# A change to a kernel

A Trainium2 kernel in Tile. Each change is traced through the code before it is run; then its result is given, and at the end why.

## The inputs

From the reference program:

~~~python
D_MODEL = 2048
BATCH = 1
SEQ = 256
DEPTH = 2
CHUNK = 64
N_MEM = 256
EPS = 1e-6
HG_HEADS = 4
HG_DK = 128
HG_DV = 128
HG_QK = HG_HEADS * HG_DK
HG_W = HG_HEADS * HG_DV
RET_HEADS = 4
RET_DK = 128
RET_DV = 128
RET_QK = RET_HEADS * RET_DK
RET_W = RET_HEADS * RET_DV
ROPE_BASE = 10000.0
SSM_HEADS = 16
SSM_HEADDIM = 64
SSM_W = SSM_HEADS * SSM_HEADDIM
SSM_STATE = 128
SSM_GROUPS = 4
SSM_HPG = SSM_HEADS // SSM_GROUPS
SSM_CONV = 4
SSM_CONV_CH = SSM_W + 2 * SSM_GROUPS * SSM_STATE
MIX_W = HG_W + RET_W + SSM_W
MIX_SPLITS = (HG_QK, HG_QK, HG_W, HG_W, RET_QK, RET_QK, RET_W, RET_W, SSM_W, SSM_CONV_CH, SSM_HEADS)
IN_COLS = 2 * HG_QK + 2 * HG_W + 2 * RET_QK + 2 * RET_W + SSM_W + SSM_CONV_CH + SSM_HEADS
XA_HEADS = 4
XA_HEADDIM = 128
XA_W = XA_HEADS * XA_HEADDIM
FFN_DIM = 5632
FFN_CONV = 3
kernel_name = 'hybrid_hgrn2_retnet_mamba2_stream_encoder'
~~~

The reference program's inputs, by name, type and shape:

~~~text
x: float32 [1, 256, 2048]
mem: float32 [1, 256, 2048]
w_in: float32 [2, 2048, 7184]
w_out: float32 [2, 2048, 2048]
hg_lb_logits: float32 [2, 512]
hg_norm: float32 [2, 512]
ret_norm: float32 [2, 512]
ssm_conv_w: float32 [2, 4, 2048]
ssm_conv_b: float32 [2, 2048]
ssm_dt_bias: float32 [2, 16]
ssm_A_log: float32 [2, 16]
ssm_D: float32 [2, 16]
ssm_norm: float32 [2, 1024]
norm_mix: float32 [2, 2048]
norm_xattn: float32 [2, 2048]
norm_mem: float32 [2, 2048]
xa_wq: float32 [2, 2048, 512]
xa_wkv: float32 [2, 2048, 1024]
xa_wo: float32 [2, 512, 2048]
norm_ffn: float32 [2, 2048]
ffn_w_up: float32 [2, 2048, 11264]
ffn_conv_w: float32 [2, 3, 11264]
ffn_conv_b: float32 [2, 11264]
ffn_w_down: float32 [2, 5632, 2048]
norm_final: float32 [2048]
~~~

## The kernel

This version passes the check below. Parts that the changes do not touch are left out, as marked.

~~~python
import numpy as np
import concourse.bass as bass
from concourse import mybir
F32 = mybir.dt.float32
F32R = mybir.dt.float32r
U8 = mybir.dt.uint8
AF = mybir.ActivationFunctionType
ALU = mybir.AluOpType
AX = mybir.AxisListType
P = 128
T = 256
D = 2048
KD = D // P
DEPTH = 2
NL = DEPTH
HEADS = 4
GROUPS = 4
FF = 5632
NPAIR = FF // P
HALF = NPAIR // 2
EPS = 1e-6
SCALE = 128 ** -0.5
def _blk(c0):
    return slice(c0, c0 + P)
def _steps_a(w, jobs, kgroups):
    out = []
    for gi, kg in enumerate(kgroups):
        for job, cols in jobs:
            out.append(dict(kind="A", w=w, tiles=[
                (job, cols, kt, gi == 0 and kt == kg[0], gi == len(kgroups) - 1 and kt == kg[-1]) for kt in kg]))
    return out
def _wave(w, jobs, kts):
    return [dict(kind="A", w=w, tiles=[(job, cols, kt, kt == kts[0], kt == kts[-1]) for job, cols in jobs for kt in kts[i:i + 2]])
            for i in range(0, len(kts), 2)]
def _steps_b(w, job, cols, per):
    return [dict(kind="B", w=w, job=job, cols=cols, width=len(cols), kts=list(range(k, k + per)),
                 first=k == 0, last=k + per == KD) for k in range(0, KD, per)]
K16 = [list(range(8)), list(range(8, 16))]
def layer_plan():
    s = []
    hf = [(("hf", i), _blk(512 + i * P)) for i in range(4)]
    hq = [(("hq", i), _blk(i * P)) for i in range(4)]
    hg = [(("hg", i), _blk(1536 + i * P)) for i in range(4)]
    s += _wave("w_in", hf, list(range(KD)))
    for j in hq:
        s += _steps_a("w_in", [j], K16)
# ... lines 47 to 62 left out
    wo = [(("out", i), _blk(i * P)) for i in range(16)]
    kg = [list(range(4)) + list(range(8, 12)), list(range(12, 16)) + list(range(4, 8))]
    s += _wave("w_out", wo[:4], kg[0] + kg[1])
    for j in wo[4:]:
        s += _steps_a("w_out", [j], kg)
    q = [(("q", i), _blk(i * P)) for i in range(4)]
    s += _wave("xa_wq", q, list(range(KD)))
    for i in range(4):
        s += _steps_a("xa_wkv", [(("k", i), _blk(i * P))], K16)
    for h in range(2):
        s += _steps_b("xa_wkv", ("v", h), np.r_[512 + 256 * h:768 + 256 * h], 4)
    s += _wave("xa_wo", [(("wo", b), _blk(b * P)) for b in range(4)], list(range(4)))
    for b0 in range(4, 16, 2):
        s.append(dict(kind="A", w="xa_wo", tiles=[(("wo", b), _blk(b * P), kt, kt == 0, kt == 3)
                                                  for b in (b0, b0 + 1) for kt in range(4)]))
    for half in range(2):
        gu = [((n, i), _blk(c + i * P)) for i in range(half * HALF, (half + 1) * HALF) for n, c in (("g", 0), ("u", FF))]
        if half == 0:
            s += _wave("ffn_w_up", gu[:4], list(range(KD)))
            gu = gu[4:]
        for j in gu:
            s += _steps_a("ffn_w_up", [j], K16)
        o = half * HALF
        kg = [list(range(o, o + 8)), list(range(o + 8, o + 15)), list(range(o + 15, o + 22))]
        dn = [(("dn", half, b), _blk(b * P)) for b in range(16)]
        s += _wave("ffn_w_down", dn[:4], list(range(o, o + HALF)))
        for j in dn[4:]:
            s += _steps_a("ffn_w_down", [j], kg)
    return s
def step_len(st):
    if st["kind"] == "A":
        return P * len(st["tiles"])
    if st["kind"] == "B":
        return st["width"] * len(st["kts"])
    raise ValueError(st["kind"])
GROUP_MAX = 1056
NWARM = 14
def group_steps(plan):
    groups, cur, n = [], [], 0
    for st in plan:
        ln = step_len(st)
        if cur and (n + ln > GROUP_MAX or len(cur) == 1):
            groups.append(cur)
            cur, n = [], 0
        cur.append(st)
        n += ln
    groups.append(cur)
    off = 0
    out = []
    for g in groups:
        out.append((off, g))
        off += P * sum(step_len(st) for st in g)
    return out, off
def stream_layout(weights, l):
    groups, total = group_steps(layer_plan())
    out = np.empty(total, np.float32)
    for off, g in groups:
        ws = g
        n = sum(step_len(st) for st in ws)
        v = out[off:off + P * n].reshape(P, n)
        c = 0
        for st in ws:
            w = weights[st["w"]][l]
            if st["kind"] == "A":
                for _, cols, kt, _, _ in st["tiles"]:
                    v[:, c:c + P] = w[kt * P:(kt + 1) * P, cols]
                    c += P
            else:
                for kt in st["kts"]:
                    v[:, c:c + st["width"]] = w[kt * P:(kt + 1) * P, st["cols"]]
                    c += st["width"]
    return out
_PAR = [("norm_mix", 16), ("norm_xattn", 16), ("norm_mem", 16), ("norm_ffn", 16), ("hg_norm", 4), ("ret_norm", 4),
        ("ssm_norm", 8), ("scw", 64), ("scb", 16), ("ssd", 8), ("fcw", 3 * 88), ("fcb", 88), ("lb", 4),
        ("dtb", 16), ("alog", 16)]
PCOL = {}
# ... lines 139 to 142 left out
PLAYER = _n
NPAR = DEPTH * PLAYER + 16
def par_layout(a):
    out = np.empty((P, NPAR), np.float32)
    def chan(v):
        return v.reshape(-1, P).T
    for l in range(DEPTH):
        def put(key, v):
            o = l * PLAYER + PCOL[key]
            out[:, o:o + v.shape[1]] = v
        for k in ("norm_mix", "norm_xattn", "norm_mem", "norm_ffn", "hg_norm", "ret_norm", "ssm_norm"):
            put(k, chan(a[k][l]))
        put("scw", np.concatenate([chan(a["ssm_conv_w"][l][j]) for j in range(4)], 1))
        put("scb", chan(a["ssm_conv_b"][l]))
        put("ssd", chan(np.repeat(a["ssm_D"][l], 64)))
        put("fcw", np.concatenate([chan(a["ffn_conv_w"][l][j]) for j in range(3)], 1))
        put("fcb", chan(a["ffn_conv_b"][l]))
        put("lb", chan(a["hg_lb_logits"][l]))
        put("dtb", np.broadcast_to(a["ssm_dt_bias"][l][None, :], (P, 16)))
        put("alog", np.broadcast_to(a["ssm_A_log"][l][None, :], (P, 16)))
    out[:, DEPTH * PLAYER:] = chan(a["norm_final"])
    return out
CID, CONE, CTRI, NCON = 0, 128, 256, 384
def con_layout():
    f = np.float32
    out = np.empty((P, NCON), f)
    i = np.arange(P)
    out[:, CID:CID + P] = np.eye(P)
    out[:, CONE:CONE + P] = 1.0
    out[:, CTRI:CTRI + P] = i[:, None] <= i[None, :]
    inv = f(10000.0) ** (-np.arange(64, dtype=f) / f(64))
    ang = np.arange(T, dtype=f)[:, None] * inv[None, :]
    rot = np.empty((P, 2, T), f)
    rot[:, 0] = np.tile(np.cos(ang).T, (2, 1))
    rot[:, 1] = np.concatenate([-np.sin(ang).T, np.sin(ang).T], 0)
    dec = np.empty((P, HEADS, T), f)
    t = np.arange(T)[None, :] - i[:, None]
    for h in range(HEADS):
        g = np.log1p(-(2.0 ** (-5.0 - h)))
        dec[:, h] = np.where(t >= 0, np.exp(np.maximum(t, 0) * g) * SCALE, 0.0)
    masks = np.zeros((P, 7, P), f)
    masks[:, 0, :] = np.eye(P)
    for n in range(6):
        h = 1 << n
        masks[:, n + 1, :] = ((i[:, None] // (2 * h) == i[None, :] // (2 * h))
                              & (i[:, None] // h % 2 == 0) & (i[None, :] // h % 2 == 1))
    return out, masks, rot, dec
def build(tc, ws, xT, memT, par, con, masks, rot, dec, outT):
    nc = tc.nc
    act, dve, pe, gp = nc.scalar, nc.vector, nc.tensor, nc.gpsimd
    pc = tc.alloc_tile_pool(name="const", bufs=1)
    pw = tc.alloc_tile_pool(name="weights", bufs=1)
    pp = tc.alloc_tile_pool(name="pages", bufs=1)
    pt = tc.alloc_tile_pool(name="temps", bufs=1)
    ps_pool = tc.alloc_tile_pool(name="psum", bufs=1, space=bass.MemoryType.PSUM)
    pd = tc.alloc_tile_pool(name="dram", bufs=1, space=bass.MemoryType.DRAM)
    CDS = [pd.tile([GROUPS, 4, 2, P], F32, name=f"CD{i}") for i in range(DEPTH)]
    PAR = pc.tile([P, NPAR], F32, name="PAR")
    CON = pc.tile([P, NCON], F32, name="CON")
    MSK = pc.tile([P, 7, P], U8, name="MSK")
    ident = CON[:, CID:CID + P]
    ones = CON[:, CONE:CONE + P]
    tri = CON[:, CTRI:CTRI + P]
    X = [pc.tile([P, 4, T], F32, name=f"X{i}") for i in range(4)]
    H = [pc.tile([P, 2 * T], F32R, name=f"H{i}") for i in range(KD)]
    R = pc.tile([P, T], F32, name="R")
    RM = pc.tile([P, T], F32, name="RM")
    ACC = pc.tile([P, T], F32, name="ACC")
    RC = pc.tile([P, 2], F32, name="RC")
    RMC = pc.tile([P, 2], F32, name="RMC")
    LBC = pc.tile([P, DEPTH, 3, HEADS], F32, name="LBC")
    HGW = pc.tile([P, DEPTH, HEADS], F32, name="HGW")
    UPAD = [pc.tile([P, 2, T + 4], F32, name=f"UPAD{i}") for i in range(2)]
    def xb(kt):
        return X[kt // 4][:, kt % 4, :]
    def pcol(l, key, i, n=1):
        o = l * PLAYER + PCOL[key] + i
        return PAR[:, o:o + n]
    names = {}
    def nm(s):
        names[s] = names.get(s, 0) + 1
        return f"{s}_{names[s]}"
    def page(i, shape, dt, name):
        return pp.tile(shape, dt, name=nm(name), tag=f"pg{i}", bufs=1)
    def tmp(tag, shape, dt=F32, bufs=2):
        return pt.tile(shape, dt, name=nm(tag), tag=tag, bufs=bufs)
    flags = set()
    gens = []
    free = {"pj": 5, "ms": 3}
    jobs = {}
    def start(g):
        gens.append(g)
    def advance():
        for g in list(gens):
            try:
                next(g)
            except StopIteration:
                gens.remove(g)
    def need(key):
        n = 0
        while key not in flags:
            advance()
            n += 1
            assert n < 2000, key
    def wait(*keys):
        while any(k not in flags for k in keys):
            yield
    def take(n):
        while free["ms"] < n:
            yield
        free["ms"] -= n
    def bank():
        return ps_pool.tile([P, 512], F32, name=nm("ms"), tag="ms", bufs=3)
    def give(n=1):
        free["ms"] += n
    def pj():
        n = 0
        while not free["pj"]:
            advance()
            n += 1
            assert n < 2000
        free["pj"] -= 1
        return ps_pool.tile([P, 512], F32, name=nm("pj"), tag="pj", bufs=5)
    table = [None]
    def fn(out, src, f, **kw):
        want = "natural_log_exp_and_others" if f in (AF.Exp, AF.Ln) else "silu_and_others" if f in (AF.Silu, AF.Tanh) else table[0]
        if want != table[0]:
            act.preload_act_table_set(want)
            table[0] = want
        act.activation(out, src, f, **kw)
    def tt(out, a, b, op):
        dve.tensor_tensor(out, a, b, op)
    def newton(v, out):
        fn(out, v, AF.Ln)
        fn(out, out, AF.Exp, scale=-0.5)
        yield
        t = tmp("w", [P, 2, T])
        t = t[:, 0, :] if len(v.shape) == 2 else t
        dve.scalar_tensor_tensor(t, out, -0.5, out, ALU.mult, ALU.mult)
        tt(t, t, v, ALU.mult)
        dve.scalar_tensor_tensor(out, t, 1.5, out, ALU.add, ALU.mult)
    def gen_rstd(acc_key, acc, out, outc, key):
        yield from wait(acc_key)
        yield
        while lock.get("v"):
            yield
        lock["v"] = 1
        yield from take(1)
        ps = bank()
        pe.matmul(ps[:, :T], ones, acc, start=True, stop=True)
        yield
        v = tmp("v", [P, T], bufs=1)
        dve.tensor_scalar(v, ps[:, :T], 1.0 / D, EPS, ALU.mult, ALU.add)
        give()
        yield
        yield from newton(v, out)
        lock["v"] = 0
        flags.add(key)
        if outc is not None:
            yield
            yield from take(1)
            ps = bank()
            for i in range(2):
                pe.matmul(ps[:, i:i + 1], out[:, i * P:(i + 1) * P], ident[:, 0:1], start=True, stop=True)
            yield
            act.copy(outc, ps[:, 0:2])
            give()
            flags.add(key + ("c",))
    def split_hl(dst, src, w=None):
        if w is None:
            fn(dst[:, :T], src, AF.Copy)
        else:
            fn(dst[:, :T], src, AF.Copy, scale=w)
    def split_lo(dst, src, w=None):
        if w is None:
            tt(dst[:, T:], src, dst[:, :T].bitcast(F32), ALU.subtract)
        else:
            dve.scalar_tensor_tensor(dst[:, T:], src, w, dst[:, :T].bitcast(F32), ALU.mult, ALU.subtract)
    cnt = {}
    YF = []
    lock = {}
    def gen_norm(ph, kt, w, late=False):
        if w is not None:
            split_hl(H[kt], xb(kt), w)
            if late:
                yield
                split_lo(H[kt], xb(kt), w)
                flags.add((ph, "h", kt))
                return
        while lock.get("sq", 0) == 2:
            yield
        lock["sq"] = lock.get("sq", 0) + 1
        n = cnt.get(ph, 0)
        cnt[ph] = n + 1
        if ph == ("Z",):
            if kt % 4 == 0:
                YF.append(page(11 + kt // 4, [P, 4, T], F32, "y"))
            dve.tensor_scalar(YF[kt // 4][:, kt % 4, :], xb(kt), PAR[:, DEPTH * PLAYER + kt:DEPTH * PLAYER + kt + 1], None, ALU.mult)
            if n == 0:
                fn(RC[:, 0:1], RC[:, 1:2], AF.Ln)
        sq = ACC if n == 0 else tmp("sq", [P, T], bufs=2)
        fn(sq, xb(kt), AF.Square)
        yield
        if w is not None and not late:
            split_lo(H[kt], xb(kt), w)
        if n:
            tt(ACC, ACC, sq, ALU.add)
        lock["sq"] -= 1
        flags.add((ph, "h", kt))
        if n == KD - 1:
            flags.add((ph, "acc"))
    def gen_res(ps, kt, ph, w, form, late=False):
        tt(xb(kt), xb(kt), ps[:, :T], ALU.add)
        if form == 0:
            tt(xb(kt), xb(kt), ps[:, T:], ALU.add)
        free["pj"] += 1
        yield
        if ph is not None:
            yield from gen_norm(ph, kt, w, late)
    def add_halves(out, ps):
        while lock.get("e", 0) == 3:
            yield
        lock["e"] = lock.get("e", 0) + 1
        e = tmp("e", [P, T], bufs=3)
        act.copy(e, ps[:, T:])
        yield
        tt(out, ps[:, :T], e, ALU.add)
        lock["e"] -= 1
        free["pj"] += 1
    def gen_evac(ps, out, rkey, r, key, after=None):
        yield from add_halves(out, ps)
        if r is not None:
            yield from wait(rkey)
            tt(out, out, r, ALU.mult)
        yield
        if after is not None:
            after()
        flags.add(key)
    def layer(l):
        A, C, F = ("A", l), ("C", l), ("D", l)
        pg = {}
        def pgt(i, shape, dt, name):
            pg[name] = page(i, shape, dt, name)
            return pg[name]
        def job(name, src, skey, evac, form=0):
            jobs[(l,) + name] = dict(src=src, skey=skey, evac=evac, form=form)
        hsrc = lambda kt: H[kt]
        def lazy(i, shape, dt, name):
            if name not in pg:
                pgt(i, shape, dt, name)
            return pg[name]
        def ev4(name, pgi, func, i):
            def evac(ps):
                t = lazy(pgi, [P, HEADS, T], F32, name)[:, i, :]
                return gen_evac(ps, t, (A, "R"), R, (A, name, i), (lambda: fn(t, t, func)) if func else None)
            return evac
        for i in range(4):
            job(("hf", i), hsrc, (A, "h"), ev4("hf", 8, None, i))
            job(("hq", i), hsrc, (A, "h"), ev4("hq", 10, AF.Silu, i))
            def hgev(ps, i=i):
                t = lazy(6, [P, HEADS, T], F32, "hg")[:, i, :]
                return gen_evac(ps, t, (A, "R"), R, (A, "hg", i), lambda: fn(t, t, AF.Tanh, scale=0.5))
            job(("hg", i), hsrc, (A, "h"), hgev)
        DT = tmp("DT", [P, 32], bufs=1)
        def hd_evac(h):
            def evac(pss):
                def g():
                    yield from wait((A, "R", "c"))
                    V = lazy(11, [P, 2, 512], F32, "hi")
                    for i in range(2):
                        fn(V[:, i, h * T:(h + 1) * T], pss[i][:, :T], AF.Copy, scale=RC[:, i:i + 1])
                        fn(DT[:, i * 16 + h * 8:i * 16 + h * 8 + 8], pss[i][:, T:T + 8], AF.Copy, scale=RC[:, i:i + 1])
                    free["pj"] += 2
                    flags.add((A, "hd", h))
                return g()
            return evac
        for h in range(2):
            job(("hd", h), hsrc, (A, "h"), hd_evac(h))
        MO = {}
        mopages = {}
        def mo(kt):
            return MO[kt]
        def momake(kt0, pgi):
            t = page(pgi, [P, 2, 2 * T], F32R, "mo")
            mopages[kt0] = t
            MO[kt0], MO[kt0 + 1] = t[:, 0, :], t[:, 1, :]
            return t
        def gen_out(y, r, wcols, kt0, pgs):
            n = len(pgs)
            pr, dst = {}, {}
            for p in range(n + 2):
                if p >= 2:
                    k = p - 2
                    tt(dst[k][:, :, T:], pr[k], dst[k][:, :, :T].bitcast(F32), ALU.subtract)
                    lock["pr"] -= 1
                    flags.add((A, "mo", kt0 + 2 * k))
                    flags.add((A, "mo", kt0 + 2 * k + 1))
                if 1 <= p <= n:
                    fn(dst[p - 1][:, :, :T], pr[p - 1], AF.Copy)
                if p < n:
                    while lock.get("pr", 0) == 2:
                        yield
                    lock["pr"] = lock.get("pr", 0) + 1
                    dst[p] = momake(kt0 + 2 * p, pgs[p])
                    pr[p] = tmp("pr", [P, 2, T], bufs=2)
# ... lines 448 to 450 left out
        def gen_gstd(sq, n, v, out):
            yield from take(1)
            ps = bank()
            for i in range(2):
                pe.matmul(ps[:, i * T:(i + 1) * T], ones, sq[:, i, :], start=True, stop=True)
            yield
            dve.tensor_scalar(v, ps.rearrange("p (i t) -> p i t", i=2), 1.0 / n, EPS, ALU.mult, ALU.add)
            give()
            yield
            yield from newton(v, out)
        def gen_hgrn():
            yield from wait("lb", *[(A, "hf", i) for i in range(4)])
            U = pg["hf"]
            U2 = U.rearrange("p a t -> p (a t)")
            RS = page(12, [P, HEADS * T], F32, "RS")
            fn(RS, U2, AF.Tanh, scale=0.5)
            yield
            dve.tensor_scalar(RS, RS, 1.0, 1e-18, ALU.add, ALU.max)
            K = page(9, [P, HEADS * T], F32, "hk")
            for a in range(HEADS):
# ... lines 471 to 478 left out
            A1 = page(16, [P, HEADS, P], F32, "A1")
            gp.memset(A0[:, :, 0:P], 0.0)
            gp.memset(A1, 0.0)
            gp.memset(RS.rearrange("p (m two) -> p m two", two=2)[:, :, 1:2], 0.0)
            yield
            yield from wait(*[(A, "hq", i) for i in range(4)])
            Q = pg["hq"].rearrange("p a t -> p (a t)")
            def gram64(qk):
                yield from take(1)
                b = bank()
                for a in range(HEADS):
                    for blk in range(2):
                        o = a * T + blk * P
                        pe.matmul(b[0:64, (2 * a + blk) * 64:(2 * a + blk + 1) * 64], qk[:, o:o + 64], qk[:, o + 64:o + P], start=True, stop=True)
                yield
                b4 = b[0:64].rearrange("p (a n t) -> p a n t", a=HEADS, n=2)
                act.copy(A0[0:64, :, 64:P], b4[:, :, 0, :])
                act.copy(A1[0:64, :, 64:P], b4[:, :, 1, :])
                give()
            def gram(ks, qs, mask):
                yield from take(2)
                b0, b1 = bank(), bank()
                for bb, blk in ((b0, 0), (b1, 1)):
                    for a in range(HEADS):
                        o = a * T + blk * P
                        pe.matmul(bb[:, a * P:(a + 1) * P], ks[:, o:o + P], qs[:, o:o + P], start=True, stop=True)
                yield
                m = MSK[:, mask:mask + 1, :].to_broadcast([P, HEADS, P])
                dve.copy_predicated(A0[:, :, 0:P], m, b0.rearrange("p (a t) -> p a t", a=HEADS))
                dve.copy_predicated(A1, m, b1.rearrange("p (a t) -> p a t", a=HEADS))
                give(2)
            yield from gram(K, Q, 0)
            for n in range(8):
                h = 1 << n
                QK = page(13 + n % 2, [P, HEADS * T], F32, "QK")
                def v(ap, half):
                    return ap.rearrange("p (m two h) -> p m two h", two=2, h=h)[:, :, half, :]
                fn(v(QK, 1), v(U2, 1), AF.Exp)
                if n == 0:
                    act.copy(v(QK, 0), v(K, 0))
                else:
                    fn(v(QK, 0), v(RS, 0), AF.Exp)
                yield
# ... lines 522 to 524 left out
                if n < 7:
                    m = HEADS * T // (2 * h)
                    if n == 0:
                        act.copy(v(RS, 0), v(U2, 1))
                    else:
                        tt(v(RS, 0), v(RS, 0), v(U2, 1)[:, :, h - 1:h].to_broadcast([P, m, h]), ALU.add)
                    tt(v(U2, 1), v(U2, 1), v(U2, 0)[:, :, h - 1:h].to_broadcast([P, m, h]), ALU.add)
                    yield
                    yield from gram64(QK) if n == 6 else gram(QK, QK, n + 1)
                else:
                    yield
# ... lines 536 to 544 left out
            V = pg["hi"]
            SQ = page(10, [P, HEADS, T], F32, "SQ")
            OG = page(9, [P, HEADS, T], F32, "OG")
            VV = page(12, [P, HEADS, T], F32, "VV")
            RR = page(13, [P, HEADS, T], F32, "RR")
            G = pg["hg"]
            def fin(half):
                b = slice(2 * half, 2 * half + 2)
                yield from gen_o(V, A0, A1, lambda ps: fn(SQ[:, b, :], ps, AF.Square),
                                 lambda ps: dve.scalar_tensor_tensor(OG[:, b, :], G[:, b, :], 1.0, ps, ALU.add, ALU.mult), half)
                yield from gen_gstd(SQ[:, b, :], P, VV[:, b, :], RR[:, b, :])
                yield from gen_out(lambda i: OG[:, 2 * half + i, :], lambda i: RR[:, 2 * half + i, :],
                                   lambda i: HGW[:, l, 2 * half + i:2 * half + i + 1], 2 * half, [half])
                if ((A, "mo", 1) in flags) and ((A, "mo", 3) in flags):
                    flags.add((A, "hgdone"))
# ... lines 560 to 574 left out
        XSP = [2, 3, 4, 5]
        def conv_evac(i):
            def evac(ps):
                def g():
                    up = UPAD[i // 2 % 2]
                    while ("u", i // 2 % 2, i % 2) in lock:
                        yield
                    lock["u", i // 2 % 2, i % 2] = 1
                    yield from add_halves(up[:, i % 2, 4:], ps)
                    yield from wait((A, "R"))
                    tt(up[:, i % 2, 4:], up[:, i % 2, 4:], R, ALU.mult)
                    yield
                    t = lazy(XSP[i // 4], [P, 4, T], F32, f"xbc{i // 4}")[:, i % 4, :]
                    fn(t, up[:, i % 2, 4:], AF.Identity, bias=pcol(l, "scb", i), scale=pcol(l, "scw", 48 + i))
                    yield
                    for k in (2, 1, 0):
                        dve.scalar_tensor_tensor(t, up[:, i % 2, 1 + k:1 + k + T], pcol(l, "scw", 16 * k + i), t, ALU.mult, ALU.add)
                    del lock["u", i // 2 % 2, i % 2]
                    flags.add((A, "xbc_", i))
                    if i % 4 == 3:
                        yield
                        yield from wait(*[(A, "xbc_", k) for k in range(i - 3, i)])
                        t4 = pg[f"xbc{i // 4}"]
                        fn(t4, t4, AF.Silu)
                        flags.add((A, "xbc", i // 4))
# ... lines 600 to 605 left out
                def g():
                    if i >= 4:
                        yield from wait((A, "hgdone"))
                    t4 = lazy(7 + 3 * (i // 4), [P, 4, T], F32, f"z{i // 4}")
                    t = t4[:, i % 4, :]
                    yield from add_halves(t, ps)
                    yield from wait((A, "R"))
                    tt(t, t, R, ALU.mult)
                    yield
                    if i % 4 == 3:
                        fn(t4, t4, AF.Silu)
                        flags.add((A, "z", i // 4))
# ... lines 618 to 621 left out
        CD = CDS[l]
        CUM = tmp("CUM", [P, 32], bufs=1)
        W0 = tmp("W0", [P, 16], bufs=1)
        LA = tmp("LA", [P, 32], bufs=1)
        def gen_dt():
            yield from wait((A, "hd", 0), (A, "hd", 1))
            s = [tmp(f"sm{i}", [P, 32], bufs=1) for i in range(4)]
            AE = tmp("AE", [P, 16], bufs=1)
# ... lines 630 to 651 left out
            ps = bank()
            pe.matmul(ps[:, 0:32], tri, LA, start=True, stop=True)
            pe.matmul(ps[:, 32:64], ones, LA, start=True, stop=True)
            pe.matmul(ps[0:32, P:2 * P], LA, tri, start=True, stop=True)
            yield
            CT = tmp("CT", [32, P], bufs=1)
            act.copy(CT, ps[0:32, P:2 * P])
            for c in range(2):
                nc.sync.dma_start(CD[:, :, c, :].rearrange("g r t -> (g r) t"), CT[c * 16:(c + 1) * 16, :])
# ... lines 661 to 664 left out
        def gen_ssm():
            yield from wait((A, "dt"), (A, "hgdone"), (A, "xbc", 0), (A, "xbc", 1))
            XS = [pg["xbc0"], pg["xbc1"]]
            V = [page(8 + i, [P, 16, 64], F32, "sv") for i in range(2)]
# ... lines 669 to 680 left out
            BT, CT_ = pg["xbc2"], pg["xbc3"]
            DE = page(11, [P, 4, T], F32, "DE")
            DS = page(12, [P, 8, P], F32, "DS")
            D1, SM = DS[:, 0:4, :], DS[:, 4:7, :]
            for g in range(GROUPS):
# ... lines 686 to 688 left out
                pss = bank()
                pe.matmul(pss[:, 0:T], BT[:, g, 0:P], CT_[:, g, :], start=True, stop=True)
                pe.matmul(pss[:, T:T + P], BT[:, g, P:T], CT_[:, g, P:T], start=True, stop=True)
                if g == GROUPS - 1:
                    flags.add((A, "scores"))
                yield
                s3 = pss[:, 0:3 * P].rearrange("p (b t) -> p b t", b=3)
                tt(SM[:, 0::2, :], s3[:, 0::2, :], tri.unsqueeze(1).to_broadcast([P, 2, P]), ALU.mult)
                act.copy(SM[:, 1, :], s3[:, 1, :])
                give()
                yield
# ... lines 700 to 714 left out
                for r in range(4):
                    hd = 4 * g + r
                    rows = slice(64 * (r % 2), 64 * (r % 2) + 64)
                    o = (r // 2) * T
                    pe.matmul(py[rows, o:o + T], V[0][:, hd, :], DE[:, r, :], start=True, stop=False)
                    pe.matmul(py[rows, o + P:o + T], V[1][:, hd, :], D1[:, r, :], start=False, stop=True)
                yield
                y2 = XS[g // 2][:, 2 * (g % 2):2 * (g % 2) + 2, :]
# ... lines 723 to 730 left out
        def gen_ssm_norm(half):
            yield from wait((A, "y", 2 * half), (A, "y", 2 * half + 1))
            Y = pg[f"xbc{half}"]
            Z = page(7 + 3 * half, [P, 4, T], F32, "zsq")
            fn(Z, Y, AF.Square)
            yield
            tt(Z[:, 0::2, :], Z[:, 0::2, :], Z[:, 1::2, :], ALU.add)
            yield
            yield from gen_gstd(Z[:, 0::2, :], T, Z[:, 1::2, :], Z[:, 0::2, :])
            yield from wait((A, "scores" if half == 0 else "ydone"))
            yield from gen_out(lambda b: Y[:, b, :], lambda b: Z[:, b // 2 * 2, :], lambda b: pcol(l, "ssm_norm", 4 * half + b),
                               8 + 4 * half, ([4, 5], [8, 9])[half])
        def r_evac(name, pgi, i):
            def evac(ps):
                def g():
                    yield from wait((A, "hgdone"))
                    yield from gen_evac(ps, lazy(pgi, [P, 4, T], F32, name)[:, i, :], None, None, (A, name, i))
                return g()
            return evac
# ... lines 750 to 753 left out
        def rv_evac(h):
            def evac(pss):
                def g():
                    V = lazy(15, [P, 2, 512], F32, "rv")
                    for i in range(2):
                        fn(V[:, i, h * T:(h + 1) * T], pss[i][:, :T], AF.Copy, scale=RC[:, i:i + 1])
                    free["pj"] += 2
                    flags.add((A, "rv", h))
                    yield
                return g()
            return evac
# ... lines 765 to 767 left out
        def gen_ret(p):
            b0, b1 = 2 * p, 2 * p + 1
            if not p:
                yield from wait((A, "hgdone"), (A, "R"))
                ret["cs"] = tmp("ya", [P, 2, T])
                ret["A0"] = page(16, [P, HEADS, T], F32, "rA0")
                ret["A1"] = tmp("ya", [P, HEADS, P])
                nc.sync.dma_start(ret["cs"], rot)
                nc.sync.dma_start(ret["A0"], dec)
                nc.sync.dma_start(ret["A1"], dec[:, :, 0:P])
            for name in ("rq", "rk"):
                yield from wait((A, name, b0), (A, name, b1))
                if "R" not in ret:
                    ret["R"] = 1
                    tt(ret["cs"], ret["cs"], R.unsqueeze(1).to_broadcast([P, 2, T]), ALU.mult)
                U = pg[name][:, b0:b0 + 2, :]
                W = tmp("w", [P, 2, T])
                for o in (0, 64):
                    act.copy(W[o:o + 64], U[64 - o:128 - o])
                tt(U, U, ret["cs"][:, 0:1, :].to_broadcast([P, 2, T]), ALU.mult)
                tt(W, W, ret["cs"][:, 1:2, :].to_broadcast([P, 2, T]), ALU.mult)
# ... lines 789 to 793 left out
            for i in range(2):
                a = b0 + i
                pe.matmul(bk[i][:, 0:T], k[:, a, 0:P], q[:, a, :], start=True, stop=True)
                pe.matmul(bk[i][:, T:T + P], k[:, a, P:T], q[:, a, P:T], start=True, stop=True)
            yield
            for i in range(2):
# ... lines 800 to 805 left out
            OG, SQ, VV = q[:, b0:b0 + 2, :], k[:, b0:b0 + 2, :], A0[:, b0:b0 + 2, :]
            yield from gen_o(pg["rv"], A0, A1, lambda ps: fn(SQ, ps, AF.Square), lambda ps: act.copy(OG, ps), p)
            yield from gen_gstd(SQ, P, VV, SQ)
            G = pg["rg"]
# ... lines 810 to 816 left out
        MH = {}
        MHP = [2, 3, 6, 10, 12, 13, 14, 15]
        def gen_mem():
            yield from wait((A, "mo", 5), (A, "mo", 7), (A, "mo", 13), (A, "mo", 15))
            raw = {}
            def fetch(p):
                if p < KD // 2:
                    raw[p] = tmp("ya", [P, 2, T])
                    nc.sync.dma_start(raw[p], memT[:, 2 * p:2 * p + 2, :])
            fetch(0)
# ... lines 827 to 829 left out
            for p in range(KD // 2):
                t = page(MHP[p], [P, 2, 2 * T], F32R, "mh")
                for b in range(2):
# ... lines 833 to 835 left out
                    if l == 0:
                        while lock.get("sq", 0) == 2:
                            yield
                        lock["sq"] = lock.get("sq", 0) + 1
                        sq = RM if kt == 0 else tmp("sq", [P, T], bufs=2)
                        fn(sq, raw[p][:, b, :], AF.Square)
                    yield
                    split_lo(MH[kt], raw[p][:, b, :], pcol(l, "norm_mem", kt))
                    if l == 0:
                        if kt:
                            tt(RM, RM, sq, ALU.add)
                        lock["sq"] -= 1
                    flags.add((C, "m", kt))
                    yield
                fetch(p + 2)
            flags.add("accm")
        def qk_evac(name, pgi, r, rkey, i):
            def evac(ps):
                return gen_evac(ps, lazy(pgi, [P, 4, T], F32, name)[:, i, :], rkey, r, (C, name, i))
            return evac
# ... lines 856 to 858 left out
        def v_evac(h):
            def evac(pss):
                def g():
                    yield from wait(("RM", "c"))
                    V = lazy(4, [P, 2, 512], F32, "v")
                    for i in range(2):
                        fn(V[:, i, h * T:(h + 1) * T], pss[i][:, :T], AF.Copy, scale=RMC[:, i:i + 1])
                    free["pj"] += 2
                    flags.add((C, "v", h))
                    yield
                return g()
            return evac
        for h in range(2):
            job(("v", h), lambda kt: MH[kt], (C, "m"), v_evac(h))
        OT = {}
        ppages = {}
        def gen_attn(a):
# ... lines 876 to 878 left out
            for i in range(2):
                pe.matmul(ps[:, i * T:(i + 1) * T], pg["q"][:, a, i * P:(i + 1) * P], pg["k"][:, a, :], start=True, stop=True)
            yield
            mx = tmp("mx", [P, 2])
# ... lines 883 to 904 left out
            yield
            pT = ppages["t", a // 2][:, a % 2]
            act.copy(pT, ps.rearrange("p (m t) -> p m t", m=2))
            give()
            yield
            yield from wait((C, "v", a // 2))
            yield from take(1)
            ps = bank()
            for m in range(2):
                pe.matmul(ps[:, :T], pg["v"][:, m, a * P:(a + 1) * P], pT[:, m, :], start=m == 0, stop=m == 1)
            yield
            if a % 2 == 0:
                t = page((11, 16)[a // 2], [P, 2, 2 * T], F32R, "oT")
                OT[a], OT[a + 1] = t[:, 0, :], t[:, 1, :]
            split_hl(OT[a], ps[:, :T])
            split_lo(OT[a], ps[:, :T])
            give()
            flags.add((C, "o", a))
        for i in range(16):
            job(("wo", i), lambda kt: OT[kt], (C, "o"), (lambda i: lambda ps: gen_res(ps, i, F, pcol(l, "norm_ffn", i), 1, True))(i), form=1)
        G = {}
        def gu_evac(i, which):
            def evac(ps):
                def g():
                    up = UPAD[i % 2]
                    while ("u", i % 2, which) in lock:
                        yield
                    lock["u", i % 2, which] = 1
                    yield from add_halves(up[:, which, 4:], ps)
                    yield from wait((F, "R"))
                    if not which:
                        flags.add((F, "g", i))
                        return
                    yield from wait((F, "g", i))
                    tt(up[:, :, 4:], up[:, :, 4:], R.unsqueeze(1).to_broadcast([P, 2, T]), ALU.mult)
                    yield
                    y = tmp("ya", [P, 2, T])
                    for b in range(2):
                        c = NPAIR * b + i
                        fn(y[:, b, :], up[:, b, 4:], AF.Identity, bias=pcol(l, "fcb", c), scale=pcol(l, "fcw", 176 + c))
                    yield
                    for k in (1, 0):
                        for b in range(2):
                            c = NPAIR * b + i
                            dve.scalar_tensor_tensor(y[:, b, :], up[:, b, 2 + k:2 + k + T], pcol(l, "fcw", 88 * k + c), y[:, b, :], ALU.mult, ALU.add)
                    del lock["u", i % 2, 0]
                    del lock["u", i % 2, 1]
                    yield
                    fn(y[:, 0, :], y[:, 0, :], AF.Silu)
                    yield
                    tt(y[:, 0, :], y[:, 0, :], y[:, 1, :], ALU.mult)
                    yield
                    ii = i % HALF
                    if ii % 2 == 0:
                        t = page(ii // 2, [P, 2, 2 * T], F32R, "g")
                        G[i], G[i + 1] = t[:, 0, :], t[:, 1, :]
                    split_hl(G[i], y[:, 0, :])
                    yield
                    split_lo(G[i], y[:, 0, :])
                    flags.add((F, "gg", i))
                return g()
            return evac
        for i in range(NPAIR):
            job(("g", i), hsrc, (F, "h"), gu_evac(i, 0))
            job(("u", i), hsrc, (F, "h"), gu_evac(i, 1))
        last = l == NL - 1
        nxt = ("Z",) if last else ("A", l + 1)
        for b in range(16):
            job(("dn", 0, b), lambda kt: G[kt], (F, "gg"), (lambda b: lambda ps: gen_res(ps, b, None, None, 0))(b))
            job(("dn", 1, b), lambda kt: G[kt], (F, "gg"),
                (lambda b: lambda ps: gen_res(ps, b, nxt, None if last else pcol(l + 1, "norm_mix", b), 0))(b))
        def begin_a():
            start(gen_rstd((A, "acc"), ACC, R, RC, (A, "R")))
            start(gen_hgrn())
            start(gen_dt())
            start(gen_ssm())
            start(gen_ssm_norm(0))
            start(gen_ssm_norm(1))
            start(gen_ret(0))
            start(gen_ret(1))
        def begin_b():
            start(gen_mem())
            if l == 0:
                start(gen_rstd("accm", RM, RM, RMC, ("RM",)))
        def begin_c():
            start(gen_rstd((C, "acc"), ACC, R, None, (C, "R")))
            for a in range(4):
                start(gen_attn(a))
        def gen_squares():
            yield from wait(*[(F, "h", kt) for kt in range(KD)])
            S = [page(12 + i, [P, 4 * T], F32, "xsq") for i in range(2)]
            for i in range(4):
                fn(S[min(i, 1)], X[i].rearrange("p k t -> p (k t)"), AF.Square)
                yield
                if i:
                    tt(S[0], S[0], S[1], ALU.add)
            tt(S[0][:, 0:512], S[0][:, 0:512], S[0][:, 512:1024], ALU.add)
            tt(ACC, S[0][:, 0:T], S[0][:, T:2 * T], ALU.add)
            flags.add((F, "acc"))
        def begin_d():
            start(gen_squares())
            start(gen_rstd((F, "acc"), ACC, R, None, (F, "R")))
# ... lines 1007 to 1010 left out
    for l in range(NL):
        gl, _ = group_steps(plan)
        for off, g in gl:
            gi = len(groups)
            groups.append((l, off, g))
            c = 0
            for st in g:
                st = dict(st, l=l, g=gi, c=c, n=step_len(st))
                c += st["n"]
                steps.append(st)
    raws = {}
    def load(gi):
        if gi >= len(groups) or gi in raws:
            return
        l, off, g = groups[gi]
        t = pw.tile([P, GROUP_MAX], F32, name=nm("raw"), tag="raw", bufs=5)
        raws[gi] = t
        n = sum(step_len(st) for st in g)
        nc.sync.dma_start(t[:, :n], ws[l][off:off + P * n].rearrange("(p n) -> p n", p=P))
    WMAX = 4 * 264
    def split_w_hi(j):
        if j < len(steps):
            st = steps[j]
            n = st["n"]
            st["raw"] = raws[st["g"]][:, st["c"]:st["c"] + n]
            st["wh"] = pw.tile([P, WMAX], F32R, name=nm("wh"), tag="wh", bufs=5)
            fn(st["wh"][:, :n], st["raw"], AF.Copy)
    def split_w_lo(j):
        if j < len(steps):
            st = steps[j]
            n = st["n"]
            st["wl"] = pw.tile([P, WMAX], F32R, name=nm("wl"), tag="wl", bufs=4)
            tt(st["wl"][:, :n], st["raw"], st["wh"][:, :n].bitcast(F32), ALU.subtract)
            if j + 1 == len(steps) or steps[j + 1]["g"] != st["g"]:
                load(st["g"] + 5)
    begins = {}
    done = []
    def matmuls(st):
        l = st["l"]
        wh, wl = st["wh"], st["wl"]
        if st["kind"] == "A":
            for i, (name, _, kt, first, last) in enumerate(st["tiles"]):
                if first and (l, name) in begins:
                    begins.pop((l, name))()
                jb = jobs[(l,) + name]
                need(jb["skey"] + (kt,))
                if first:
                    jb["ps"] = pj()
                ps = jb["ps"]
                s = jb["src"](kt)
                a = slice(i * P, (i + 1) * P)
                if jb["form"] == 0:
                    pe.matmul(ps, wh[:, a], s, start=first, stop=False)
                    pe.matmul(ps[:, :T], wl[:, a], s[:, :T], start=False, stop=last)
                else:
                    pe.matmul(ps[:, :T], wh[:, a], s[:, :T], start=first, stop=False)
                    pe.matmul(ps[:, :T], wh[:, a], s[:, T:], start=False, stop=False)
                    pe.matmul(ps[:, :T], wl[:, a], s[:, :T], start=False, stop=last)
                if last:
                    done.append((jb["evac"], ps))
        else:
            jb = jobs[(l,) + st["job"]]
            w = st["width"]
            if st["first"]:
                jb["ps"] = [pj(), pj()]
            for i, kt in enumerate(st["kts"]):
                need(jb["skey"] + (kt,))
                s = jb["src"](kt)
                f, e = st["first"] and i == 0, st["last"] and i == len(st["kts"]) - 1
                a = slice(i * w, (i + 1) * w)
                for t in range(2):
                    ps = jb["ps"][t][:, :w]
                    xh, xl = s[:, t * P:(t + 1) * P], s[:, T + t * P:T + (t + 1) * P]
                    pe.matmul(ps, xh, wh[:, a], start=f, stop=False)
                    pe.matmul(ps, xh, wl[:, a], start=False, stop=False)
                    pe.matmul(ps, xl, wh[:, a], start=False, stop=e)
            if st["last"]:
                done.append((jb["evac"], jb["ps"]))
    with tc.manual_schedule():
        act.preload_act_table_set("silu_and_others")
        table[0] = "silu_and_others"
        for u in UPAD:
            gp.memset(u, 0.0)
        nc.sync.dma_start(PAR[:, 0:KD], par[:, 0:KD])
        for i in range(8):
# ... lines 1096 to 1099 left out
        for _ in range(NWARM):
            pe.matmul(warm[:, 0:T], UPAD[0][:, 0, 0:P], UPAD[0][:, 0, 0:T], start=True, stop=True)
        def first_h(i):
            for kt in (2 * i, 2 * i + 1):
                w = pcol(0, "norm_mix", kt)
                split_hl(H[kt], xb(kt), w)
                split_lo(H[kt], xb(kt), w)
                flags.add((("A", 0), "h", kt))
        def gen_first():
            for kt in range(KD):
                yield from gen_norm(("A", 0), kt, None)
        def gen_lb():
            lg = [pcol(l, "lb", 0, 4) for l in range(DEPTH)]
            m, s, r = [tmp(f"lb{i}", [P, 4], bufs=1) for i in range(3)]
            e = [tmp(f"lbe{i}", [P, 4], bufs=1) for i in range(DEPTH)]
            tt(m, lg[0], lg[1], ALU.max)
            for l in range(DEPTH):
                tt(e[l], lg[l], m, ALU.subtract)
                fn(e[l], e[l], AF.Exp)
            tt(s, e[0], e[1], ALU.add)
            dve.reciprocal(r, s)
            for l in range(DEPTH):
                tt(e[l], e[l], r, ALU.mult)
            tt(s, e[0], e[1], ALU.add)
            tt(r, e[0], e[0], ALU.subtract)
            tt(m, s, e[0], ALU.subtract)
            for l, lb in ((0, r), (1, m)):
                dve.tensor_scalar(LBC[:, l, 0, :], lb, -0.5, 0.5, ALU.mult, ALU.add)
                dve.tensor_copy(LBC[:, l, 1, :], lb)
                dve.tensor_scalar(LBC[:, l, 2, :], lb, 0.5, -0.5, ALU.mult, ALU.add)
                dve.tensor_scalar(HGW[:, l, :], pcol(l, "hg_norm", 0, 4), 0.5, None, ALU.mult)
            flags.add("lb")
            yield
        start(gen_first())
        for j in range(2):
            first_h(j)
            split_w_hi(j)
            split_w_lo(j)
        split_w_hi(2)
        for j, st in enumerate(steps):
            if j == 0 or st["l"] != steps[j - 1]["l"]:
                for k, f in layer(st["l"]).items():
                    begins[(st["l"], k)] = f
            if 2 <= j + 2 < 8:
                first_h(j + 2)
            split_w_hi(j + 3)
            split_w_lo(j + 2)
            for ev, ps in done:
                start(ev(ps))
            done.clear()
            matmuls(st)
            if j == 3:
                nc.sync.dma_start(CON, con)
            if j == 5:
                nc.sync.dma_start(PAR[:, KD:PLAYER], par[:, KD:PLAYER])
            if j == 9:
                nc.sync.dma_start(PAR[:, PLAYER:], par[:, PLAYER:])
                mf = page(16, [P, 7, P], F32, "mf")
                nc.sync.dma_start(mf, masks)
                gp.tensor_copy(MSK, mf)
            if j == 13:
                start(gen_lb())
            advance()
        for ev, ps in done:
            start(ev(ps))
        start(gen_rstd((("Z",), "acc"), ACC, R, None, ("RZ",)))
        need(("RZ",))
        for i, k, n in ((0, 0, 1), (0, 1, 3), (1, 0, 4), (2, 0, 4), (3, 0, 4)):
            y = YF[i][:, k:k + n, :]
            tt(y, y, R.unsqueeze(1).to_broadcast([P, n, T]), ALU.mult)
            nc.sync.dma_start(outT[:, 4 * i + k:4 * i + k + n, :], y)
    for p in (ps_pool, pd, pt, pp, pw, pc):
        p.release()
def kernel(x, mem, w_in, w_out, hg_lb_logits, hg_norm, ret_norm, ssm_conv_w, ssm_conv_b, ssm_dt_bias, ssm_A_log, ssm_D,
           ssm_norm, norm_mix, norm_xattn, norm_mem, xa_wq, xa_wkv, xa_wo, norm_ffn, ffn_w_up, ffn_conv_w, ffn_conv_b,
           ffn_w_down, norm_final):
    import concourse.bacc as _bacc
    import concourse.tile as _tile
    from concourse.bass_utils import run_bass_kernel_spmd as _run
    a = {k: np.asarray(v) for k, v in locals().items() if not k.startswith("_")}
    con, masks, rot, dec = con_layout()
    arrays = {
        "xT": np.ascontiguousarray(a["x"].reshape(T, KD, P).transpose(2, 1, 0)),
        "memT": np.ascontiguousarray(a["mem"].reshape(T, KD, P).transpose(2, 1, 0)),
        "par": par_layout(a), "con": con, "masks": masks, "rot": rot, "dec": dec,
    }
    for l in range(DEPTH):
        arrays[f"ws{l}"] = stream_layout(a, l)
    nc = _bacc.Bacc("TRN2", target_bir_lowering=False, num_devices=1)
    d = {k: nc.dram_tensor(k, v.shape, mybir.dt.from_np(v.dtype), kind="ExternalInput").ap() for k, v in arrays.items()}
    out = nc.dram_tensor("outT", (P, KD, T), F32, kind="ExternalOutput").ap()
    with _tile.TileContext(nc) as tc:
        build(tc, [d[f"ws{l}"] for l in range(DEPTH)], d["xT"], d["memT"], d["par"], d["con"], d["masks"], d["rot"], d["dec"], out)
    r = _run(nc, [arrays], core_ids=[0])
    return np.ascontiguousarray(r.results[0]["outT"].transpose(2, 1, 0)).reshape(1, T, D)
~~~

## The check

Each version is built for the chip and then run in the instruction-level simulator with its race detector on. The run must end, and the outputs must be finite and agree with the reference within bounds. A version can fail by a data race, a semaphore race, a deadlock, NaN or inf, wrong values, a read of memory that it has not written, or a refusal by the build. The simulator fills memory that was never written with NaN and refuses most reads of bytes that still belong to an earlier tile. Tile gives a tile its slot at its first write; tiles of one tag take their slots in the order in which the code first writes them, while other ready work may be reordered; a deadlock over slots is found when the kernel is built.

## Change 1, to the kernel above

~~~diff
--- before.py
+++ after.py
@@ -97,6 +97,7 @@
     raise ValueError(st["kind"])
 GROUP_MAX = 1056
 NWARM = 14
+BACKLOG = 8.0
 def group_steps(plan):
     groups, cur, n = [], [], 0
     for st in plan:
@@ -187,9 +188,26 @@
         masks[:, n + 1, :] = ((i[:, None] // (2 * h) == i[None, :] // (2 * h))
                               & (i[:, None] // h % 2 == 0) & (i[None, :] // h % 2 == 1))
     return out, masks, rot, dec
+class Metered:
+    def __init__(self, engine, rate, fixed, fast=()):
+        self.engine, self.rate, self.fixed, self.fast, self.us = engine, rate, fixed, fast, 0.0
+    def __getattr__(self, name):
+        f = getattr(self.engine, name)
+        if name == "preload_act_table_set":
+            def g(*a):
+                self.us += 1.28
+                return f(*a)
+            return g
+        def g(out, *a, **k):
+            n = 1
+            for d in out.shape[1:]:
+                n *= d
+            self.us += (n / (2 if name in self.fast else 1) + self.fixed) / self.rate
+            return f(out, *a, **k)
+        return g
 def build(tc, ws, xT, memT, par, con, masks, rot, dec, outT):
     nc = tc.nc
-    act, dve, pe, gp = nc.scalar, nc.vector, nc.tensor, nc.gpsimd
+    act, dve, pe, gp = Metered(nc.scalar, 1200.0, 190), Metered(nc.vector, 960.0, 64, ("tensor_scalar",)), nc.tensor, nc.gpsimd
     pc = tc.alloc_tile_pool(name="const", bufs=1)
     pw = tc.alloc_tile_pool(name="weights", bufs=1)
     pp = tc.alloc_tile_pool(name="pages", bufs=1)
@@ -230,14 +248,25 @@
     gens = []
     free = {"pj": 5, "ms": 3}
     jobs = {}
-    def start(g):
-        gens.append(g)
-    def advance():
-        for g in list(gens):
+    late = {"dve": 0.0, "act": 0.0}
+    def start(g, first=False):
+        if first:
+            gens.insert(sum(f for _, f in gens), (g, True))
+        else:
+            gens.append((g, False))
+    def advance(all_of_them=True):
+        for e in list(gens):
+            g, first = e
+            if not (first or all_of_them) and (late["dve"] + dve.us > BACKLOG or late["act"] + act.us > BACKLOG):
+                continue
             try:
                 next(g)
             except StopIteration:
-                gens.remove(g)
+                gens.remove(e)
+    def step_done(us):
+        for k, e in (("dve", dve), ("act", act)):
+            late[k] = max(0.0, late[k] + e.us - us)
+            e.us = 0.0
     def need(key):
         n = 0
         while key not in flags:
@@ -938,6 +967,9 @@
                     yield from wait((F, "g", i))
                     tt(up[:, :, 4:], up[:, :, 4:], R.unsqueeze(1).to_broadcast([P, 2, T]), ALU.mult)
                     yield
+                    while lock.get("ya", 0) == 2:
+                        yield
+                    lock["ya"] = lock.get("ya", 0) + 1
                     y = tmp("ya", [P, 2, T])
                     for b in range(2):
                         c = NPAIR * b + i
@@ -961,6 +993,7 @@
                     split_hl(G[i], y[:, 0, :])
                     yield
                     split_lo(G[i], y[:, 0, :])
+                    lock["ya"] -= 1
                     flags.add((F, "gg", i))
                 return g()
             return evac
@@ -1145,7 +1178,7 @@
             split_w_hi(j + 3)
             split_w_lo(j + 2)
             for ev, ps in done:
-                start(ev(ps))
+                start(ev(ps), True)
             done.clear()
             matmuls(st)
             if j == 3:
@@ -1159,7 +1192,8 @@
                 gp.tensor_copy(MSK, mf)
             if j == 13:
                 start(gen_lb())
-            advance()
+            advance(False)
+            step_done(st["n"] / P * 0.325)
         for ev, ps in done:
             start(ev(ps))
         start(gen_rstd((("Z",), "acc"), ACC, R, None, ("RZ",)))
~~~

### Trace

1. The hunks in order.
 - `BACKLOG = 8.0` is a Python constant.
 - `Metered` wraps the scalar and vector engines and adds up estimated microseconds. It touches no memory.
 - `start` gains a `first` list position, `advance` gains a throttle, and `step_done` drains the estimate. They alter the emission order of all generators, and so the tags `pg*`, `ms`, `pj`, `e`, `sq`, `w`, `ya`, `pr`.
 - `gu_evac` gains a Python lock `ya` with limit 2 around the tag `ya` (bufs=2), released after `split_lo(G[i], ...)`.
 - Evacuations inside the loop start with `True`.
 - The loop ends with `advance(False)` and `step_done(st["n"] / P * 0.325)`.

2. Does the wrapper change any instruction? `g(out, *a, **k)` forwards everything to `f` and returns its result. Printed calls such as `act.copy(outc, ps[:, 0:2])`, `dve.reciprocal(r, s)` and `dve.copy_predicated(A1, m, ...)` pass the output first and positionally, and each has a `shape`. `preload_act_table_set` has its own branch taking positional arguments. `__getattr__` fires only for missing attributes, so `us` and `rate` resolve normally. Operands and engines stay as they were.

3. Does a name collide? The dictionary `late` in `build` is shadowed by the parameter `late` of `gen_norm` and `gen_res`. Those use only the boolean; `advance` and `step_done` see the dictionary. `gens` now holds tuples, added only in `start` and removed as `gens.remove(e)`. No collision.

4. List position. With two first entries, `sum(f for _, f in gens)` is 2 and a third enters at index 2, behind them and ahead of all background work. Evacuations therefore stay FIFO among themselves. Those after the loop are appended at the end, behind any remaining first ones, which keeps their order too.

5. Can the throttle starve for ever? A 1024-column step has n/P = 8 and drains 2.6 us. If the backlog exceeds 8, background generators are skipped only in `advance(False)`. `need` and `pj` call `advance()` with the default True, so everything moves. An evacuation waiting on `(A, "R")` holds a `pj` bank; after five such banks `pj()` advances all until `gen_rstd` sets the flag. The `n < 2000` bound counts passes while each generator needs tens. No starvation.

6. The lock `ya`, first trips. i=0 with `which=1` takes count 1, i=1 count 2. i=2 first waits for `("u", 0, ...)`, deleted after i=0's conv, then waits at count 2. i=0 releases after `split_lo(G[0], y[:, 0, :])`, its last read of y. Middle trip, i=22: `page(0)` is rewritten; its former readers are the `dn` half 0 matmuls, which precede `g` half 1 in the plan. Last trip, i=43: `dn` half 1 needs `(F, "gg", 43)`, set after the decrement, so the count returns to 0 before the next layer.

7. Can odd i run before even and miss `G[i + 1]`? Both evacuations are first entries in list order with equal yields, and a lock freed by i=0 is seen by the earliest waiter. i=1 cannot overtake i=0. Closed by the FIFO of step 4.

8. Other users of `ya`, which do not take the lock. `gen_ret(0)` takes two after `(A, "hgdone")`, when every earlier `gg` is done. `gen_mem` waits for `mo` 5 and 7 (both ret halves) and then rotates raws. The FFN waits for `(F, "R")`, which needs all `wo`, hence K and all memory blocks. The phases do not overlap.

9. `sq`: can a delayed `gen_mem` hold a slot while evacuations pass it? The lock caps live tiles at two, and a third is created only after one decrement. Tile allocates slots from a free pool at first write, so the freed slot serves. `e` is capped at 3 likewise, and `pr` at 2. `newton` makes `w` and finishes with it without a yield.

10. ACC and YF. `sq = ACC if n == 0` in the C phase needs `out` matmuls, which need `mo`, long after the A rstd read ACC. The FFN ACC is written by `gen_squares` after all `(F, "h", kt)`. For X, could a first-class `dn` 0 evacuation change it before the delayed squares? `dn` needs `gg`, that needs `(F, "R")`, that needs `(F, "acc")`. In phase Z, YF appends occur in kt order by FIFO.

11. R, RC, RMC. `hd_evac` waits for `(A, "R", "c")`. `rv_evac` has no wait and reads RC. Two unfinished `hd` jobs hold 4 of 5 `pj` banks, so an `rv` pair cannot get two banks until they drain, which needs RC. `v_evac` waits for `("RM", "c")`. Overwriting R in C needs all `out` blocks, hence all A users emitted.

12. Pages written by prioritised evacuations. `r_evac` and z with i >= 4 wait for `hgdone`. xbc goes to pages 2 to 5, whose former G tiles were read by matmuls already emitted. `z0` on page 7 and `rv` on page 15 have no printed `hgdone` wait. Is either the page of hgrn's `A0`, which a throttled `gen_hgrn` could still read when `rv` claims it? The `A0` line and the projection plan lie in omitted parts of gen_hgrn and layer_plan. What shows: four `rq` and four `rk` evacuations each hold one bank until `hgdone`, so if those precede `rv`, `pj()` forces `hgdone` at the sixth. Not decidable beyond that.

13. Background against background. One advance may now stop midway, favouring earlier entries. `gen_ssm_norm(0)` stands before `(1)`, and the `out` matmuls need `mo` 8 to 11 too. `gen_mem` waits for 13 and 15 but not 9 and 11, while its page 2 held `xbc0`, read by norm half 0. Half 0 precedes half 1 in the list and in data, so it leads. The `begins` for `gen_mem` are in omitted lines.

14. PSUM. `ms` remains counted by `take`/`give` at 3 and `pj` at 5, total 8 banks. No new access exists on either side.

15. Weighing. No compute instruction changed; emission order did, and with it where `fn` emits its table loads, and the printed flags and locks carry the dependences. The riskiest new placement is `rv` on page 15 ahead of a throttled `gen_hgrn`; a miss there would be a slot cycle found at build. The banks held by `r_evac` through `yield from wait((A, "hgdone"))` would close it, if the hidden plan has the expected order. The forecast is a pass, with deadlock as the main alternative.

Verdict before the run: it passes the check (chance of passing: 72 in 100).

### Result

The version passed the check.

## Why change 1 passed

A near version deadlocked:

~~~text
DeadlockException: Deadlock detected!
Tile ya_13_6225 (needed by I-6226, InstActivation from kernel.py::206) is waiting for a slot of tag 'ya' of pool 'temps' (bufs=2); all of that tag's slots are held by ya_11_6131, ya_12_6134.
Tile raw_200_6264 (needed by I-6265, InstDMACopy from kernel.py::1058) is waiting for a slot of tag 'raw' of pool 'weights' (bufs=5); all of that tag's slots are held by raw_195_6113, raw_196_6141, raw_197_6176, raw_198_6204, raw_199_6234.
If the tiles on a line above must be live at the same time, raise bufs= for their tag or give some of them another tag.
  line 1221, in kernel: with _tile.TileContext(nc) as tc:
~~~

From that version to this one:

~~~diff
--- before.py
+++ after.py
@@ -98,5 +98,5 @@
 GROUP_MAX = 1056
 NWARM = 14
-BACKLOG = 9
+BACKLOG = 8.0
 def group_steps(plan):
     groups, cur, n = [], [], 0
@@ -968,4 +968,7 @@
                     tt(up[:, :, 4:], up[:, :, 4:], R.unsqueeze(1).to_broadcast([P, 2, T]), ALU.mult)
                     yield
+                    while lock.get("ya", 0) == 2:
+                        yield
+                    lock["ya"] = lock.get("ya", 0) + 1
                     y = tmp("ya", [P, 2, T])
                     for b in range(2):
@@ -991,4 +994,5 @@
                     yield
                     split_lo(G[i], y[:, 0, :])
+                    lock["ya"] -= 1
                     flags.add((F, "gg", i))
                 return g()
~~~

The easiest place to break is the tag `ya`, with `bufs=2`, in `gu_evac`. After `del lock["u", i % 2, 0]`, a y is still used over four more passes: Silu, product, `split_hl`, `split_lo`. A queued pair that takes the freed UPAD half in that pass reaches `y = tmp("ya", [P, 2, T])` two passes later. If i=0 and i=1 are both live, i=2 then writes a third y. Its first ACT write stands in the program ahead of the `split_hl` that each older one still needs, also on ACT, so no slot comes free.

The near version's message shows this. By the printed calls, `gen_ret` takes two `ya` tiles and `gen_mem` eight, so `ya_11`, `ya_12` and `ya_13` are likely the y of i=0, 1 and 2 in layer 0. The `raw` line is likely a knock-on: its refill waits for weight splits behind the stuck work.

Here `while lock.get("ya", 0) == 2: yield` keeps the third y unwritten until `split_lo(G[i], y[:, 0, :])` of an older one is emitted. The near version also has `BACKLOG = 9`, and that value too can shift the emission order; 8.0 without the lock is not run. The earlier kernel had no lock; likely its unthrottled `gen_squares` and `gen_rstd` delivered `(F, "R")` before pairs piled up. The rule on slots comes from the message and the check's text.

On a chip. No chip run of this version is shown, and a pass in the simulator leaves that open.

The trace in hindsight. Step 6 decided it: it runs i=0, 1, 2 through the lock and finds the release after the last read of y. It does not say what a third y would cause, namely a slot cycle in ACT order.

Step 5 is false in "An evacuation waiting on `(A, "R")` holds a `pj` bank; after five such banks": `add_halves` executes `free["pj"] += 1` before `gen_evac` waits for R, and the same holds in `conv_evac` and `gu_evac`. Those waiters hold 0 banks; `hd_evac` holds two, but waits for `(A, "R", "c")`. Progress rests on the full passes in `need` and `pj`, and on the estimate draining each step.

Steps 12 and 13 rested partly on left-out lines. The pass settles their doubts about page 15 and the `mo` order for this emission.

To carry over. When a change reorders or throttles the generators that emit a fixed program, count for each tag how many tiles can be open between first write and last emitted use, and check that a lock spans that whole stretch, as the `ya` lock does here, rather than a shorter one such as the UPAD lock.
